# One hybrid layer step: gated SSD, short convolution, projections, final norm

A Trainium2 kernel in Tile, and a series of changes to it. Each change is traced through the code, then its result is given.

The kernel streams weight tiles through `load` and `split`, which cuts each into a float32r high part and a remainder. `product` accumulates three matmuls per block into a PSUM tile of tag `pj`. Vector, scalar and GpSimd instructions turn each projection except `dt` into a convolution input, a gate or a short-convolution term. Generators (`decays`, then one `ssd_group` per head group) emit the state-space work in pieces between projections, passing tiles through the `ssd` pool and the `pss` banks. The output projection is added to the residual in `r`, a final normalisation scales it and the result is stored. The framework tracks every tile access, inserts the semaphore waits, and hands a slot to a new tile only when the old one's accessors are done.

## The inputs

The reference program's inputs, by name, type and shape:

~~~text
x_prompt: float32 [1, 256, 2048]
x_sample: float32 [8, 8, 2048]
state_ssm: float32 [1, 8, 32, 64, 128]
state_conv_ssd: float32 [1, 8, 3, 3072]
state_conv_short: float32 [1, 8, 2, 2048]
norm_w: float32 [1, 2048]
w_in: float32 [1, 2048, 13344]
conv_ssd_w: float32 [1, 4, 3072]
conv_ssd_b: float32 [1, 3072]
dt_bias: float32 [1, 32]
a_log: float32 [1, 32]
d_skip: float32 [1, 32]
ssd_norm_w: float32 [1, 2048]
conv_short_w: float32 [1, 3, 2048]
w_out: float32 [1, 4096, 2048]
final_norm_w: float32 [2048]
~~~

## The kernel

This version passes the check below.

~~~python
from contextlib import ExitStack
import numpy as np
import concourse.bass as bass
import concourse.tile as tile
from concourse import mybir
from concourse._compat import with_exitstack
F32 = mybir.dt.float32
F32R = mybir.dt.float32r
AF = mybir.ActivationFunctionType
ALU = mybir.AluOpType
PSUM = bass.MemoryType.PSUM
DRAM = bass.MemoryType.DRAM
P = 128
DM = 2048
TP = 256
NB = 8
NL = 8
TS = NB * NL
T = TP + TS
KT = DM // P
H = 32
G = 4
HPG = H // G
HD = 64
NS = 128
NXT = 24
NSH = 16
EPS = 1e-6
KH = 8
KQ = 4
PW = TP + 3 + NB * (NL + 3)
CW = PW - 3
SW = TP + 2 + NB * (NL + 2)
SC = SW - 2
V_NW = 0
V_CW = V_NW + KT
V_CB = V_CW + NXT * 4
V_D = V_CB + NXT
V_SN = V_D + NSH
V_SW = V_SN + NSH
V_FN = V_SW + NSH * 3
NV = V_FN + KT
C_ID = 0
C_U = C_ID + P
C_U2 = C_U + P
C_CB = C_U2 + TS
C_L = C_CB + TS
C_L2 = C_L + P
C_BM = C_L2 + TS
C_SX = C_BM + NB
C_SB = C_SX + 2 * P
NC_ = C_SB + 2 * P
NKEEP = C_SX
BETWEEN = (1, 1, 1, 2)
NE = 6
RATE = 3
def schedule():
    out = []
    short = [[(k, j) for k in ("sc", "sv", "sz", "sb")] for j in range(NSH)]
    for g in range(G):
        out += [("B", g), ("C", g)] + [("dt", 0)] * (g == 0)
        out += [("x", HPG // 2 * g + j) for j in range(4)]
        out += [("z", HPG // 2 * g + j) for j in range(4)]
        for _ in range(BETWEEN[g]):
            out += short.pop(0)
    return out + sum(short, [])
@with_exitstack
def hymba_step(ctx: ExitStack, tc: tile.TileContext, A, O):
    nc = tc.nc
    V, S, PE, GP, SP = nc.vector, nc.scalar, nc.tensor, nc.gpsimd, nc.sync
    def pool(name, bufs=1, **kw):
        return ctx.enter_context(tc.tile_pool(name=name, bufs=bufs, **kw))
    cp = pool("const")
    wp = pool("w")
    tp = pool("tmp", 2)
    psj = pool("psj", 3, space=PSUM)
    pss = pool("pss", 4, space=PSUM)
    dr = pool("dram", space=DRAM)
    def sm(name):
        return pss.tile([P, 512], F32, name=name, tag="sm")
    def bc(ap, shape):
        return ap.to_broadcast(shape)
    def win(t, at, *dims):
        v = t[:, at:at + 1]
        return bass.AP(v.tensor, v.offset, [v.ap[0], *[list(d) for d in dims]])
    xpool = ctx.enter_context(tc.tile_pool(name="x", bufs=1, side="right"))
    xh = xpool.tile([P, KT, T], F32R, name="xh")
    xl = xpool.tile([P, KT, T], F32R, name="xl")
    tiles = schedule()
    nin = len(tiles)
    raws, splits = {}, {}
    NTILE = nin + 2 * (DM // P)
    def load(i):
        if i >= NTILE or i in raws:
            return
        got = []
        for hf in range(2):
            r = wp.tile([P, KH, P], F32, name=f"wr{i}_{hf}", tag="wr", bufs=3)
            if i < nin:
                src = A["w_in"][i, :, hf * KH:(hf + 1) * KH, :]
            else:
                d, part = divmod(i - nin, 2)
                k0 = part * KT + hf * KH
                src = A["w_out"][d, :, k0:k0 + KH, :]
            SP.dma_start(r, src)
            got.append(r)
        raws[i] = got
    def split_quarter(i, q):
        r = raws[i][q * KQ // KH][:, (q * KQ) % KH:(q * KQ) % KH + KQ, :]
        h = wp.tile([P, KQ, P], F32R, name=f"wh{i}_{q}", tag="wh", bufs=5)
        l = wp.tile([P, KQ, P], F32R, name=f"wl{i}_{q}", tag="wl", bufs=5)
        S.copy(h, r)
        V.tensor_sub(l, r, h.bitcast(F32))
        return h, l
    def split(i):
        if i >= NTILE or i in splits:
            return
        load(i)
        splits[i] = [split_quarter(i, q) for q in range(KT // KQ)]
    def product(ps, i, hi, lo, start=True, stop=True):
        for k in range(KT):
            h, l = splits[i][k // KQ]
            h, l = h[:, k % KQ, :], l[:, k % KQ, :]
            PE.matmul(ps, h, hi(k), start=start and k == 0, stop=False)
            PE.matmul(ps, l, hi(k), start=False, stop=False)
            PE.matmul(ps, h, lo(k), start=False, stop=stop and k == KT - 1)
        del splits[i], raws[i]
    st = ctx.enter_context(ExitStack())
    sp0 = st.enter_context(tc.tile_pool(name="start", bufs=1))
    xr = sp0.tile([P, KT, T], F32, name="xr")
    vec = cp.tile([P, NV], F32, name="vec")
    S.dma_start(vec, A["vec"])
    for i in range(2):
        raws[i] = [sp0.tile([P, KH, P], F32, name=f"wr{i}_{hf}") for hf in range(2)]
    for q in range(KT // KQ):
        for k in range(q * KQ, (q + 1) * KQ, 2):
            SP.dma_start(xr[:, k:k + 2, :], A["x"][:, k:k + 2, :])
            if k == q * KQ:
                for i in range(2):
                    SP.dma_start(raws[i][k // KH][:, k % KH:k % KH + KQ, :], A["w_in"][i, :, k:k + KQ, :])
    con = cp.tile([P, NKEEP], F32, name="con")
    S.dma_start(con, A["con"][:, :NKEEP])
    con2 = sp0.tile([P, NC_ - NKEEP], F32, name="con2")
    S.dma_start(con2, A["con"][:, NKEEP:])
    hv = cp.tile([H, 2], F32, name="hv")
    S.dma_start(hv, A["hv"])
    cst = cp.tile([P, NXT, NB, 3], F32, name="cst")
    S.dma_start(cst, A["cst"])
    sst = cp.tile([P, NSH, NB, 2], F32, name="sst")
    S.dma_start(sst, A["sst"])
    ident = con[:, C_ID:C_ID + P]
    U = con[:, C_U:C_U + P]
    U2 = con[:TS, C_U2:C_U2 + TS]
    comb = con[:, C_CB:C_CB + TS]
    L1 = con[:, C_L:C_L + P]
    L2 = con[:TS, C_L2:C_L2 + TS]
    bm = con[:TS, C_BM:C_BM + NB]
    sel = cp.tile([P, 4, P], F32R, name="sel")
    cso = cp.tile([P, NXT, NB + 1, 3], F32, name="cso")
    sso = cp.tile([P, NSH, NB + 1, 2], F32, name="sso")
    ones = cp.tile([P, 1], F32, name="ones")
    GP.memset(ones, 1.0)
    epst = cp.tile([P, 1], F32, name="epst")
    GP.memset(epst, EPS)
    pads = []
    for n in range(3):
        t = cp.tile([P, PW], F32, name=f"pad{n}")
        GP.memset(t[:, 0:3], 0.0)
        pads.append(t)
    spads = [t[:, 1:1 + SW] for t in pads]
    sqx = [sp0.tile([P, KQ, T], F32, name=f"sqx{q}") for q in range(4)]
    ps0 = [psj.tile([P, T], F32, name=f"pj{i}", tag="pj") for i in range(2)]
    for q in range(KT // KQ):
        ks = slice(q * KQ, (q + 1) * KQ)
        wq = []
        for i in range(2):
            wq.append(split_quarter(i, q))
        for k in range(q * KQ, (q + 1) * KQ):
            nwk = vec[:, V_NW + k:V_NW + k + 1]
            S.activation(xh[:, k, :], xr[:, k, :], AF.Copy, scale=nwk)
            V.scalar_tensor_tensor(out=xl[:, k, :], in0=xr[:, k, :], scalar=nwk,
                                   in1=xh[:, k, :].bitcast(F32), op0=ALU.mult, op1=ALU.subtract)
        if q < 3:
            GP.tensor_tensor(out=sqx[q], in0=xr[:, ks, :], in1=xr[:, ks, :], op=ALU.mult)
        else:
            S.activation(sqx[q], xr[:, ks, :], AF.Square)
        for k in range(q * KQ, (q + 1) * KQ):
            for i in range(2):
                h, l = wq[i][0][:, k % KQ, :], wq[i][1][:, k % KQ, :]
                PE.matmul(ps0[i], h, xh[:, k, :], start=k == 0, stop=False)
                PE.matmul(ps0[i], l, xh[:, k, :], start=False, stop=False)
                PE.matmul(ps0[i], h, xl[:, k, :], start=False, stop=k == KT - 1)
    acc = sqx[0]
    for q in range(1, 4):
        V.tensor_tensor(out=acc, in0=acc, in1=sqx[q], op=ALU.add)
    TOFF = (0, P, T - P)
    def rstd(accs, width, name):
        p1 = sm(f"{name}s")
        for c, o in enumerate(TOFF):
            for n, a in enumerate(accs):
                PE.matmul(p1[:, c:c + 1], a[:, o:o + P], ones[:, 0:1],
                          start=n == 0, stop=n == len(accs) - 1)
        v = tp.tile([P, 3], F32, name=f"{name}v", tag="rv")
        s = tp.tile([P, 3], F32, name=f"{name}q", tag="rq")
        r = tp.tile([P, 3], F32, name=f"{name}r", tag="rr")
        u = tp.tile([P, 3], F32, name=f"{name}u", tag="ru")
        V.tensor_scalar(out=v, in0=p1[:, 0:3], scalar1=1.0 / width, scalar2=EPS,
                        op0=ALU.mult, op1=ALU.add)
        S.activation(s, v, AF.Sqrt)
        V.reciprocal(r, s)
        V.tensor_tensor(out=u, in0=v, in1=r, op=ALU.mult)
        V.scalar_tensor_tensor(out=u, in0=u, scalar=-0.5, in1=r, op0=ALU.mult, op1=ALU.mult)
        V.scalar_tensor_tensor(out=r, in0=u, scalar=1.5, in1=r, op0=ALU.add, op1=ALU.mult)
        p2 = sm(f"{name}b")
        for c, o in enumerate(TOFF):
            PE.matmul(p2[:, o:o + P], bc(r[:, c:c + 1], [P, P]), ident, start=True, stop=True)
        return p2[:, :T]
    def inproj(i):
        ps = psj.tile([P, T], F32, name=f"pj{i}", tag="pj")
        product(ps, i, lambda k: xh[:, k, :], lambda k: xl[:, k, :])
        return ps
    load(2)
    split(2)
    load(3)
    split(3)
    pdt = inproj(2)
    pr = rstd([acc[:, n, :] for n in range(4)], DM, "rx")
    rb = cp.tile([P, T], F32, name="rb")
    V.tensor_copy(rb, pr)
    rb2 = cp.tile([P, T], F32, name="rb2")
    V.tensor_tensor(out=rb2, in0=rb, in1=pr, op=ALU.mult)
    S.copy(sel.rearrange("p a b -> p (a b)"), con2[:, C_SX - NKEEP:C_SX - NKEEP + 4 * P])
    st.close()
    sst_ = ctx.enter_context(ExitStack())
    ssd = sst_.enter_context(tc.tile_pool(name="ssd", bufs=1, reuse_waits="tile"))
    czs = [ssd.tile([P, NB, P], F32R, name="cz0")]
    GP.memset(czs[0].bitcast(F32), 0.0)
    dt_tok = cp.tile([P, 3, H], F32, name="dt_tok")
    w_tok = cp.tile([P, 3, H], F32, name="w_tok")
    ac_tok = cp.tile([P, 3, H], F32, name="ac_tok")
    dec = cp.tile([P, (NB + 1) * H], F32, name="dec")
    acd = dr.tile([H, T], F32, name="acd")
    CH = ((0, P, P), (P, P, P), (TP, TS, TS))
    def small(name, rows=H, cols=T):
        return ssd.tile([P, 512], F32, name=name, tag="t5", bufs=7)[:rows, :cols]
    def decays():
        v, nv, u, z = small("v"), small("nv"), small("u"), small("z")
        V.tensor_tensor(out=v, in0=pdt[:H, :], in1=rb[:H, :], op=ALU.mult)
        V.tensor_scalar(out=v, in0=v, scalar1=hv[:, 0:1], scalar2=None, op0=ALU.add)
        V.scalar_tensor_tensor(out=nv, in0=v, scalar=-1.0, in1=v, op0=ALU.mult, op1=ALU.min)
        S.activation(u, nv, AF.Exp)
        an = cp.tile([H, 1], F32, name="an")
        S.activation(an, hv[:, 1:2], AF.Exp)
        V.tensor_scalar(out=z, in0=u, scalar1=2.0, scalar2=None, op0=ALU.add)
        V.reciprocal(z, z)
        yield
        V.tensor_tensor(out=z, in0=z, in1=u, op=ALU.mult)
        s, q = small("s"), small("q")
        V.tensor_tensor(out=s, in0=z, in1=z, op=ALU.mult)
        V.tensor_scalar(out=q, in0=s, scalar1=1.0 / 15, scalar2=None, op0=ALU.mult)
        for n in (13, 11, 9, 7, 5, 3):
            V.scalar_tensor_tensor(out=q, in0=q, scalar=1.0 / n, in1=s, op0=ALU.add, op1=ALU.mult)
        V.tensor_scalar(out=z, in0=z, scalar1=2.0, scalar2=None, op0=ALU.mult)
        V.scalar_tensor_tensor(out=q, in0=q, scalar=1.0, in1=z, op0=ALU.add, op1=ALU.mult)
        dtT = small("dtT")
        V.scalar_tensor_tensor(out=dtT, in0=v, scalar=0.0, in1=q, op0=ALU.max, op1=ALU.add)
        laT = small("laT")
        V.tensor_scalar(out=laT, in0=dtT, scalar1=an[:, 0:1], scalar2=-1.0,
                        op0=ALU.mult, op1=ALU.mult)
        yield
        p = sm("tr1")
        la = small("la", P, 3 * H).rearrange("p (c h) -> p c h", h=H)
        for c, (o, n, _) in enumerate(CH):
            PE.transpose(p[:n, c * H:(c + 1) * H], laT[:, o:o + n], ident[:H, :H])
            PE.transpose(p[:n, (3 + c) * H:(4 + c) * H], dtT[:, o:o + n], ident[:H, :H])
        for c, (o, n, _) in enumerate(CH):
            V.tensor_copy(la[:n, c, :], p[:n, c * H:(c + 1) * H])
            V.tensor_copy(dt_tok[:n, c, :], p[:n, (3 + c) * H:(4 + c) * H])
        yield
        pa, pf = sm("pa"), sm("pf")
        for c, (o, n, _) in enumerate(CH):
            PE.matmul(pa[:H, o:o + n], la[:n, c, :], U2 if c == 2 else U, start=True, stop=True)
            PE.matmul(pf[:H, o:o + n], la[:n, c, :], L2 if c == 2 else L1, start=True, stop=True)
        acT, wT = small("acT"), small("wT")
        V.tensor_copy(acT, pa[:H, :T])
        GP.dma_start(acd, acT)
        S.activation(wT, pf[:H, :T], AF.Exp)
        V.tensor_tensor(out=wT, in0=wT, in1=dtT, op=ALU.mult)
        lab = small("lab", TS, NB * H).rearrange("p (b h) -> p b h", h=H)
        V.tensor_tensor(out=lab, in0=bc(la[:TS, 2, :].rearrange("p (o h) -> p o h", o=1), [TS, NB, H]),
                        in1=bc(bm.rearrange("p (b o) -> p b o", o=1), [TS, NB, H]), op=ALU.mult)
        yield
        p, pd = sm("tr2"), sm("pd")
        for c, (o, n, _) in enumerate(CH):
            PE.transpose(p[:n, c * H:(c + 1) * H], acT[:, o:o + n], ident[:H, :H])
            PE.transpose(p[:n, (3 + c) * H:(4 + c) * H], wT[:, o:o + n], ident[:H, :H])
        PE.matmul(pd[:, :NB * H], bc(ones[:TS], [TS, P]), lab.rearrange("p b h -> p (b h)"), start=True, stop=True)
        PE.matmul(pd[:, NB * H:(NB + 1) * H], bc(ones, [P, P]), la[:, 1, :], start=True, stop=True)
        for c, (o, n, _) in enumerate(CH):
            V.tensor_copy(ac_tok[:n, c, :], p[:n, c * H:(c + 1) * H])
            V.tensor_copy(w_tok[:n, c, :], p[:n, (3 + c) * H:(4 + c) * H])
        S.activation(dec, pd[:, :(NB + 1) * H], AF.Exp)
    ysr = cp.tile([P, NSH, T], F32, name="ysr")
    early = cp.tile([P, NE, T], F32, name="early")
    def heads(t, g, n=P):
        return t[:n].rearrange("p (h d) -> p h d", d=HD)
    def perhead(t, n=P):
        return bc(t.rearrange("p (h o) -> p h o", o=1), [n, HPG, HD])
    def conv(ps, ct, out):
        pad = pads[ct[1] % 3]
        idx = ct[0]
        V.tensor_tensor(out=pad[:, 3:3 + TP], in0=ps[:, :TP], in1=rb[:, :TP], op=ALU.mult)
        smp = pad[:, 3 + TP:].rearrange("p (b l) -> p b l", l=NL + 3)
        GP.tensor_copy(smp[:, :, 0:3], cst[:, idx])
        V.tensor_tensor(out=smp[:, :, 3:], in0=ps[:, TP:].rearrange("p (b l) -> p b l", l=NL),
                        in1=rb[:, TP:].rearrange("p (b l) -> p b l", l=NL), op=ALU.mult)
        tail = win(pad, TP, (NL + 3, NB + 1), (1, 3))
        GP.tensor_copy(cso[:, idx], tail)
        a = tp.tile([P, CW], F32, name=f"cv{idx}", tag="cv")
        w = V_CW + 4 * idx
        V.tensor_scalar(out=a, in0=pad[:, 0:CW], scalar1=vec[:, w:w + 1], scalar2=None, op0=ALU.mult)
        for k in range(1, 4):
            V.scalar_tensor_tensor(out=a, in0=pad[:, k:k + CW], scalar=vec[:, w + k:w + k + 1],
                                   in1=a, op0=ALU.mult, op1=ALU.add)
        b = vec[:, V_CB + idx:V_CB + idx + 1]
        S.activation(out[:, :TP], a[:, :TP], AF.Silu, bias=b)
        av = win(a, TP + 3, (NL + 3, NB), (1, NL))
        S.activation(out[:, TP:].rearrange("p (b l) -> p b l", l=NL), av, AF.Silu, bias=b)
    def ssd_group(g, Bt, Ct, xs, zs):
        cz = czs[0]
        hs = slice(HPG * g, HPG * (g + 1))
        Rs = []
        for c, (o, n, _) in enumerate(CH):
            R = ssd.tile([P, HPG, n], F32, name=f"R{c}_{g}", tag=f"R{c}")
            SP.dma_start(R[:n], bc(acd[hs, o:o + n].rearrange("(u h) l -> u h l", u=1), [n, HPG, n]))
            Rs.append(R)
        E = ssd.tile([P, 4, T - P], F32, name=f"E{g}", tag="E")
        av = acd[hs, P:].rearrange("(j u) l -> u j l", u=2)
        for u in range(2):
            SP.dma_start(E[u * HD:(u + 1) * HD], bc(av[u:u + 1], [HD, 4, T - P]))
        hts = {}
        def hload(b):
            if b < NB:
                ht = ssd.tile([P, 512], F32, name=f"ht{g}_{b}", tag="ht", bufs=3)
                SP.dma_start(ht, A["h"][g, :, b, :])
                hts[b] = ht
        def t5(name, dt=F32):
            return ssd.tile([P, 512], dt, name=f"{name}_{g}", tag="t5", bufs=7)
        czv = cz.rearrange("p b m -> p (b m)")
        def blocks(part):
            return win(czv, part * NL, (P + 2 * NL, NB), (1, NL))
        cs = Ct[:, TP:].rearrange("p (b l) -> p b l", l=NL)
        S.copy(blocks(0), cs)
        V.tensor_sub(blocks(1), cs, blocks(0).bitcast(F32))
        p = sm(f"bt{g}")
        for c in range(2):
            PE.transpose(p[:, c * P:(c + 1) * P], Bt[:, c * P:(c + 1) * P], ident)
        PE.transpose(p[:TS, 2 * P:3 * P], Bt[:, TP:], ident)
        Btok = ssd.tile([P, 2 * P], F32, name=f"Btok{g}", tag="Btok")
        S.copy(Btok, p[:, :2 * P])
        bhl = ssd.tile([P, P], F32R, name=f"bhl{g}", tag="bhl")
        S.copy(bhl[:TS], p[:TS, 2 * P:3 * P])
        V.tensor_sub(bhl[TS:], p[:TS, 2 * P:3 * P], bhl[:TS].bitcast(F32))
        hload(0)
        hload(1)
        yield
        p = sm(f"cb{g}")
        CBm = ssd.tile([P, T], F32, name=f"CBm{g}", tag="CBm")
        for c, (o, n, _) in enumerate(CH):
            PE.matmul(p[:n, o:o + n], Bt[:, o:o + n], Ct[:, o:o + n], start=True, stop=True)
        V.tensor_tensor(out=CBm[:, :TP].rearrange("p (c l) -> p c l", c=2),
                        in0=p[:, :TP].rearrange("p (c l) -> p c l", c=2),
                        in1=bc(U.rearrange("p (o l) -> p o l", o=1), [P, 2, P]), op=ALU.mult)
        V.tensor_tensor(out=CBm[:TS, TP:], in0=p[:TS, TP:T], in1=U2, op=ALU.mult)
        yield
        p = sm(f"xt2{g}")
        for j in range(4):
            PE.transpose(p[:TS, j * P:(j + 1) * P], xs[j][:, TP:], ident)
        xdt = [None, None, t5("xdt2")]
        V.tensor_tensor(out=heads(xdt[2], g, TS), in0=heads(p, g, TS),
                        in1=perhead(dt_tok[:TS, 2, hs], TS), op=ALU.mult)
        xw = t5("xw2")
        V.tensor_tensor(out=heads(xw, g, TS), in0=heads(p, g, TS),
                        in1=perhead(w_tok[:TS, 2, hs], TS), op=ALU.mult)
        xhl = ssd.tile([P, 512], F32R, name=f"xhl{g}", tag="xhl")
        S.copy(xhl[:TS], xw[:TS])
        V.tensor_sub(xhl[TS:], xw[:TS], xhl[:TS].bitcast(F32))
        yield
        xst, Bst = [], []
        for q in range(2):
            p = sm(f"xs{g}_{q}")
            PE.matmul(p, sel[:, q, :], xhl, start=True, stop=True)
            x2 = ssd.tile([P, 512], F32R, name=f"xst{g}_{q}", tag=f"xst{q}")
            S.copy(x2, p)
            xst.append(x2)
            p = sm(f"bs{g}_{q}")
            PE.matmul(p[:, :P], sel[:, 2 + q, :], bhl, start=True, stop=True)
            b2 = ssd.tile([P, P], F32R, name=f"Bst{g}_{q}", tag=f"Bst{q}")
            S.copy(b2, p[:, :P])
            Bst.append(b2)
        yield
        h1 = t5("h1")
        for c in range(2):
            p = sm(f"xt{c}_{g}")
            for j in range(4):
                PE.transpose(p[:, j * P:(j + 1) * P], xs[j][:, c * P:(c + 1) * P], ident)
            xdt[c] = t5(f"xdt{c}")
            V.tensor_tensor(out=heads(xdt[c], g), in0=heads(p, g),
                            in1=perhead(dt_tok[:, c, hs]), op=ALU.mult)
            xw = t5(f"xw{c}")
            V.tensor_tensor(out=heads(xw, g), in0=heads(p, g),
                            in1=perhead(w_tok[:, c, hs]), op=ALU.mult)
            yield
            p = sm(f"st{c}_{g}")
            PE.matmul(p, Btok[:, c * P:(c + 1) * P], xw, start=True, stop=True)
            if c == 0:
                S.copy(h1, p)
            else:
                hf = t5("hf")
                GP.tensor_tensor(out=heads(hf, g), in0=heads(h1, g),
                                 in1=perhead(dec[:, NB * H + HPG * g:NB * H + HPG * (g + 1)]), op=ALU.mult)
                V.tensor_tensor(out=hf, in0=hf, in1=p, op=ALU.add)
                GP.dma_start(O["hp"][g], hf)
            yield
        py = pss.tile([P, 512], F32, name=f"py{g}", tag="py", bufs=1)
        ready = {}
        def hsplit(b):
            if b < NB:
                hload(b + 2)
                hh = ssd.tile([P, 512], F32R, name=f"hh{g}_{b}", tag="hh", bufs=2)
                hl = ssd.tile([P, 512], F32R, name=f"hl{g}_{b}", tag="hl", bufs=2)
                S.copy(hh, hts[b])
                V.tensor_sub(hl, hts[b], hh.bitcast(F32))
                ready[b] = hh, hl
        hsplit(0)
        yield
        for b in range(NB):
            hsplit(b + 1)
            ht = hts.pop(b)
            hh, hl = ready.pop(b)
            PE.matmul(py, cz[:, b, :], hh, start=b == 0, stop=False)
            PE.matmul(py, cz[:, b, :], hl, start=False, stop=b == NB - 1)
            p = sm(f"up{g}_{b}")
            q, r = b // 4, 32 * (b % 4)
            PE.matmul(p, Bst[q][r:r + 32, :], xst[q][r:r + 32, :], start=True, stop=True)
            GP.tensor_tensor(out=heads(ht, g), in0=heads(ht, g),
                             in1=perhead(dec[:, b * H + HPG * g:b * H + HPG * (g + 1)]), op=ALU.mult)
            V.tensor_tensor(out=ht, in0=ht, in1=p, op=ALU.add)
            GP.dma_start(O["hs"][g, :, b, :], ht)
            yield
        yo = t5("yo")
        S.copy(yo, py)
        for c, (o, n, _) in enumerate(CH):
            for h in range(HPG):
                at = HPG * g + h
                V.tensor_scalar(out=Rs[c][:n, h, :], in0=Rs[c][:n, h, :],
                                scalar1=ac_tok[:n, c, at:at + 1], scalar2=0.0,
                                op0=ALU.subtract, op1=ALU.min)
            S.activation(Rs[c][:n], Rs[c][:n], AF.Exp)
        S.activation(E, E, AF.Exp)
        yield
        for c, (o, n, _) in enumerate(CH):
            V.tensor_tensor(out=Rs[c][:n], in0=Rs[c][:n],
                            in1=bc(CBm[:n, o:o + n].rearrange("p (u l) -> p u l", u=1), [n, HPG, n]),
                            op=ALU.mult)
        yield
        acc = ssd.tile([P, T], F32, name=f"acc{g}", tag="acc")
        ys = []
        for j in range(4):
            ct = 4 * g + j
            pd = sm(f"pd{g}_{j}")
            for c, (o, n, _) in enumerate(CH):
                for u in range(2):
                    h = 2 * j + u
                    PE.matmul(pd[u * HD:(u + 1) * HD, o:o + n], xdt[c][:n, h * HD:(h + 1) * HD],
                              Rs[c][:n, h, :], start=True, stop=True)
            po = sm(f"po{g}_{j}")
            PE.matmul(po[:, :P], h1[:, j * P:(j + 1) * P], Ct[:, P:2 * P], start=True, stop=True)
            PE.matmul(po[:, P:P + TS], yo[:, j * P:(j + 1) * P], comb, start=True, stop=True)
            t = ssd.tile([P, T - P], F32, name=f"yt{g}_{j}", tag="yt")
            V.tensor_tensor(out=t, in0=po[:, :T - P], in1=E[:, j, :], op=ALU.mult)
            y = ssd.tile([P, T], F32, name=f"y{g}_{j}", tag="y", bufs=2)
            V.scalar_tensor_tensor(out=y, in0=xs[j], scalar=vec[:, V_D + ct:V_D + ct + 1],
                                   in1=pd[:, :T], op0=ALU.mult, op1=ALU.add)
            GP.tensor_tensor(out=y[:, P:], in0=y[:, P:], in1=t, op=ALU.add)
            gy = zs[j]
            V.tensor_tensor(out=gy, in0=y, in1=gy, op=ALU.mult)
            if j == 0:
                S.activation(acc, gy, AF.Square)
            else:
                sq = ssd.tile([P, T], F32, name=f"sq{g}_{j}", tag="sq")
                S.activation(sq, gy, AF.Square)
                GP.tensor_tensor(out=acc, in0=acc, in1=sq, op=ALU.add)
            ys.append(gy)
            yield
        yield
        pr = rstd([acc], 4 * P, f"rg{g}")
        for j in range(4):
            ct = 4 * g + j
            V.scalar_tensor_tensor(out=ysr[:, ct, :], in0=ys[j], scalar=vec[:, V_SN + ct:V_SN + ct + 1],
                                   in1=pr, op0=ALU.mult, op1=ALU.mult)
    held = {}
    ych = ycl = None
    def short(kind, j, ps):
        if kind == "sc":
            t = tp.tile([P, T], F32, name=f"c{j}", tag="sc", bufs=1)
            V.tensor_tensor(out=t, in0=ps, in1=rb2, op=ALU.mult)
            held["c"] = t
        elif kind == "sv":
            pad = spads[j % 3]
            c = held.pop("c")
            smp = pad[:, 2 + TP:].rearrange("p (b l) -> p b l", l=NL + 2)
            V.tensor_tensor(out=pad[:, 2:2 + TP], in0=ps[:, :TP], in1=c[:, :TP], op=ALU.mult)
            GP.tensor_copy(smp[:, :, 0:2], sst[:, j])
            V.tensor_tensor(out=smp[:, :, 2:], in0=ps[:, TP:].rearrange("p (b l) -> p b l", l=NL),
                            in1=c[:, TP:].rearrange("p (b l) -> p b l", l=NL), op=ALU.mult)
            GP.tensor_copy(sso[:, j], win(pad, TP, (NL + 2, NB + 1), (1, 2)))
            a = tp.tile([P, SC], F32, name=f"sa{j}", tag="cv")
            w = V_SW + 3 * j
            V.tensor_scalar(out=a, in0=pad[:, 0:SC], scalar1=vec[:, w:w + 1], scalar2=None, op0=ALU.mult)
            for k in range(1, 3):
                V.scalar_tensor_tensor(out=a, in0=pad[:, k:k + SC], scalar=vec[:, w + k:w + k + 1],
                                       in1=a, op0=ALU.mult, op1=ALU.add)
            held["a"] = a
        elif kind == "sz":
            a = held.pop("a")
            z = tp.tile([P, T], F32, name=f"sz{j}", tag="sz")
            V.tensor_tensor(out=z, in0=ps, in1=rb, op=ALU.mult)
            S.activation(z, z, AF.Silu)
            GP.tensor_tensor(out=z, in0=z, in1=rb, op=ALU.mult)
            GP.tensor_tensor(out=z[:, :TP], in0=z[:, :TP], in1=a[:, :TP], op=ALU.mult)
            av = win(a, TP + 2, (NL + 2, NB), (1, NL))
            zv = z[:, TP:].rearrange("p (b l) -> p b l", l=NL)
            GP.tensor_tensor(out=zv, in0=zv, in1=av, op=ALU.mult)
            held["z"] = z
        else:
            z = held.pop("z")
            if j < NE:
                y = early[:, j, :]
            else:
                y = tp.tile([P, T], F32, name=f"yc{j}", tag="yc")
            V.tensor_tensor(out=y, in0=ps, in1=z, op=ALU.mult)
            if j >= NE:
                S.copy(ych[:, j, :], y)
                V.tensor_sub(ycl[:, j, :], y, ych[:, j, :].bitcast(F32))
    gens = [decays()]
    group = {}
    def advance(n):
        while n and gens:
            try:
                next(gens[0])
                n -= 1
            except StopIteration:
                gens.pop(0)
    for i in [0, 1, *range(3, nin)]:
        kind, idx = tiles[i]
        if i < 2:
            ps = ps0[i]
        else:
            load(i + 2)
            split(i + 1)
            ps = inproj(i)
        if kind in "BC":
            t = ssd.tile([P, T], F32, name=f"{kind}{idx}", tag=kind, bufs=2)
            conv(ps, ((16 if kind == "B" else 20) + idx, i), t)
            group[kind] = t
        elif kind == "x":
            t = ssd.tile([P, T], F32, name=f"x{idx}", tag="xs", bufs=6)
            conv(ps, (idx, i), t)
            group.setdefault("x", []).append(t)
        elif kind == "z":
            if idx % 4 == 0:
                advance(1000)
                zs = []
                gens.append(ssd_group(idx // 4, group["B"], group["C"], group["x"], zs))
                group = {}
            z = ssd.tile([P, T], F32, name=f"z{idx}", tag="z", bufs=4)
            V.tensor_tensor(out=z, in0=ps, in1=rb, op=ALU.mult)
            S.activation(z, z, AF.Silu)
            zs.append(z)
        else:
            short(kind, idx, ps)
            if idx == NE - 1 and kind == "sb":
                advance(1000)
                sst_.close()
                fp = ctx.enter_context(tc.tile_pool(name="fin", bufs=1, reuse_waits="tile"))
                ych = fp.tile([P, NSH, T], F32R, name="ych")
                ycl = fp.tile([P, NSH, T], F32R, name="ycl")
                for n in range(NE):
                    S.copy(ych[:, n, :], early[:, n, :])
                    V.tensor_sub(ycl[:, n, :], early[:, n, :], ych[:, n, :].bitcast(F32))
                GP.dma_start(O["cs"], cso)
        advance(RATE)
    GP.dma_start(O["ss"], sso)
    ysh = xpool.tile([P, NSH, T], F32R, name="ysh", tag="xh")
    ysl = xpool.tile([P, NSH, T], F32R, name="ysl", tag="xl")
    r = fp.tile([P, KT, T], F32, name="res")
    SP.dma_start(r, A["x"])
    for n in range(NSH):
        S.copy(ysh[:, n, :], ysr[:, n, :])
        V.tensor_sub(ysl[:, n, :], ysr[:, n, :], ysh[:, n, :].bitcast(F32))
    acc = fp.tile([P, T], F32, name="acco", tag="acco")
    for d in range(KT):
        i = nin + 2 * d
        ps = psj.tile([P, T], F32, name=f"po{d}", tag="pj")
        load(i + 2)
        split(i + 1)
        product(ps, i, lambda k: ych[:, k, :], lambda k: ycl[:, k, :], stop=False)
        load(i + 3)
        split(i + 2)
        product(ps, i + 1, lambda k: ysh[:, k, :], lambda k: ysl[:, k, :], start=False)
        V.tensor_tensor(out=r[:, d, :], in0=r[:, d, :], in1=ps, op=ALU.add)
        if d == 0:
            S.activation(acc, r[:, d, :], AF.Square)
        else:
            sq = fp.tile([P, T], F32, name=f"sqo{d}", tag="sqo")
            S.activation(sq, r[:, d, :], AF.Square)
            GP.tensor_tensor(out=acc, in0=acc, in1=sq, op=ALU.add)
        S.activation(r[:, d, :], r[:, d, :], AF.Copy, scale=vec[:, V_FN + d:V_FN + d + 1])
    pr = rstd([acc], DM, "rf")
    for c in range(4):
        V.tensor_tensor(out=r[:, 4 * c:4 * c + 4, :], in0=r[:, 4 * c:4 * c + 4, :],
                        in1=bc(pr.rearrange("p (o t) -> p o t", o=1), [P, 4, T]), op=ALU.mult)
        SP.dma_start(O["y"][:, 4 * c:4 * c + 4, :], r[:, 4 * c:4 * c + 4, :])
def constants():
    c = np.zeros((P, NC_), np.float32)
    i = np.arange(P)
    c[:, C_ID:C_ID + P] = np.eye(P)
    c[:, C_U:C_U + P] = i[:, None] <= i[None, :]
    c[:, C_L:C_L + P] = i[:, None] > i[None, :]
    t = np.arange(TS)
    same = t[:, None] // NL == t[None, :] // NL
    c[:TS, C_U2:C_U2 + TS] = same & (t[:, None] <= t[None, :])
    c[:TS, C_L2:C_L2 + TS] = same & (t[:, None] > t[None, :])
    c[:TS, C_BM:C_BM + NB] = t[:, None] // NL == np.arange(NB)[None, :]
    b, part, l = i // 16, i // 8 % 2, i % 8
    c[:, C_CB:C_CB + TS] = (b * NL + l)[:, None] == t[None, :]
    rp, rb, rl = i // TS, i // NL % NB, i % NL
    cb, cpart, cl = i // 32, i // 8 % 4, i % 8
    for q in range(2):
        at = (rb[:, None] == 4 * q + cb[None, :]) & (rl[:, None] == cl[None, :])
        c[:, C_SX + q * P:C_SX + (q + 1) * P] = at & (rp[:, None] == cpart[None, :] % 2)
        c[:, C_SB + q * P:C_SB + (q + 1) * P] = at & (rp[:, None] == cpart[None, :] // 2)
    return c
_OUTS = {"y": (P, KT, T), "hp": (G, P, 512), "cs": (P, NXT, NB + 1, 3), "ss": (P, NSH, NB + 1, 2),
         "hs": (G, P, NB, 512)}
def lay_out(x_prompt, x_sample, state_ssm, state_conv_ssd, state_conv_short, norm_w, w_in, conv_ssd_w,
            conv_ssd_b, dt_bias, a_log, d_skip, ssd_norm_w, conv_short_w, w_out, final_norm_w):
    f = lambda a: np.asarray(a)
    cols = lambda a: f(a).reshape(-1, P).T
    x = np.concatenate([f(x_prompt).reshape(TP, DM), f(x_sample).reshape(TS, DM)]).T
    x = x.reshape(KT, P, T).transpose(1, 0, 2)
    w = f(w_in)[0]
    base = {"z": 0, "x": DM, "B": 2 * DM, "C": 2 * DM + 512}
    o = 2 * DM + 1024 + H
    base |= {"sz": o, "sb": o + DM, "sc": o + 2 * DM, "sv": o + 3 * DM}
    tiles = schedule()
    wi = np.zeros((len(tiles), P, KT, P), w.dtype)
    wk = w.reshape(KT, P, -1).transpose(1, 0, 2)
    for i, (kind, n) in enumerate(tiles):
        if kind == "dt":
            wi[i, :, :, :H] = wk[:, :, o - H:o]
        else:
            c = base[kind] + n * P
            wi[i] = wk[:, :, c:c + P]
    wo = f(w_out)[0].reshape(2, KT, P, KT, P)[::-1]
    wo = wo.transpose(3, 2, 0, 1, 4).reshape(KT, P, 2 * KT, P)
    vec = np.concatenate([
        cols(norm_w),
        f(conv_ssd_w)[0].reshape(4, NXT, P).transpose(2, 1, 0).reshape(P, -1),
        cols(conv_ssd_b),
        cols(np.repeat(f(d_skip).reshape(-1), HD)),
        cols(ssd_norm_w),
        f(conv_short_w)[0].reshape(3, NSH, P).transpose(2, 1, 0).reshape(P, -1),
        cols(final_norm_w),
    ], axis=1)
    hv = np.stack([f(dt_bias).reshape(H), f(a_log).reshape(H)], axis=1)
    cst = f(state_conv_ssd)[0].reshape(NB, 3, NXT, P).transpose(3, 2, 0, 1)
    sst = f(state_conv_short)[0].reshape(NB, 2, NSH, P).transpose(3, 2, 0, 1)
    h = f(state_ssm)[0].reshape(NB, G, 512, NS).transpose(1, 3, 0, 2)
    got = {"x": x, "w_in": wi, "w_out": wo, "vec": vec, "con": constants(), "hv": hv, "cst": cst, "sst": sst, "h": h}
    return {k: np.ascontiguousarray(v) for k, v in got.items()}
def kernel(**inputs):
    import concourse.bacc as bacc
    from concourse.bass_utils import run_bass_kernel_spmd
    arrays = lay_out(**inputs)
    nc = bacc.Bacc("TRN2", target_bir_lowering=False, num_devices=1)
    A = {k: nc.dram_tensor(f"in_{k}", a.shape, mybir.dt.from_np(a.dtype), kind="ExternalInput").ap()
         for k, a in arrays.items()}
    O = {k: nc.dram_tensor(f"out_{k}", s, F32, kind="ExternalOutput").ap() for k, s in _OUTS.items()}
    with tile.TileContext(nc) as tc:
        hymba_step(tc, A, O)
    r = run_bass_kernel_spmd(nc, [{f"in_{k}": a for k, a in arrays.items()}], core_ids=[0])
    got = {k: np.asarray(r.results[0][f"out_{k}"]) for k in _OUTS}
    y = got["y"].transpose(2, 1, 0).reshape(T, DM)
    cs = got["cs"].transpose(2, 3, 1, 0).reshape(NB + 1, 3, NXT * P)
    ss = got["ss"].transpose(2, 3, 1, 0).reshape(NB + 1, 2, NSH * P)
    hp = got["hp"].transpose(0, 2, 1).reshape(1, 1, H, HD, NS)
    hs = got["hs"].transpose(2, 0, 3, 1).reshape(1, NB, H, HD, NS)
    c = np.ascontiguousarray
    return (c(y[:TP].reshape(1, TP, DM)), c(y[TP:].reshape(NB, NL, DM)), c(hp), c(cs[:1][None]), c(ss[:1][None]),
            c(hs), c(cs[1:][None]), c(ss[1:][None]))
~~~

## The check

Each version is built for the chip and then run in the instruction-level simulator with its race detector on. The run must end, and the outputs must be finite and agree with the reference within bounds. A version can fail by a data race (a PSUM bank conflict among them), a semaphore race, a deadlock, NaN or inf, wrong values, a read of memory that it has not written, or a refusal by the build. The simulator fills memory that was never written with NaN and refuses most reads of bytes that still belong to an earlier tile. Tile gives a tile its slot at its first write; tiles of one tag take their slots in the order in which the code first writes them, while other ready work may be reordered; a deadlock over slots is found when the kernel is built.

## Change 1, to the kernel above

~~~diff
--- before.py
+++ after.py
@@ -138,16 +138,17 @@
             if k == q * KQ:
                 for i in range(2):
                     SP.dma_start(raws[i][k // KH][:, k % KH:k % KH + KQ, :], A["w_in"][i, :, k:k + KQ, :])
+    SP.dma_start(vec[:, KT:], A["vec"][:, KT:])
     con = cp.tile([P, NKEEP], F32, name="con")
-    S.dma_start(con, A["con"][:, :NKEEP])
+    SP.dma_start(con, A["con"][:, :NKEEP])
     con2 = sp0.tile([P, NC_ - NKEEP], F32, name="con2")
-    S.dma_start(con2, A["con"][:, NKEEP:])
+    SP.dma_start(con2, A["con"][:, NKEEP:])
     hv = cp.tile([H, 2], F32, name="hv")
-    S.dma_start(hv, A["hv"])
+    SP.dma_start(hv, A["hv"])
     cst = cp.tile([P, NXT, NB, 3], F32, name="cst")
-    S.dma_start(cst, A["cst"])
+    SP.dma_start(cst, A["cst"])
     sst = cp.tile([P, NSH, NB, 2], F32, name="sst")
-    S.dma_start(sst, A["sst"])
+    SP.dma_start(sst, A["sst"])
     ident = con[:, C_ID:C_ID + P]
     U = con[:, C_U:C_U + P]
     U2 = con[:TS, C_U2:C_U2 + TS]
~~~

The `con`, `con2`, `hv`, `cst` and `sst` loads move from the scalar queue to the sync queue, and a second load of `vec[:, KT:]` is added behind the `xr` and weight loads. Two things are to be checked: whether the two loads that write `vec[:, KT:]` are ordered with each other and with its readers, and whether each moved load lands before its tile's first read.

`S.dma_start(vec, A["vec"])` writes all 232 columns of `vec`, and `SP.dma_start(vec[:, KT:], A["vec"][:, KT:])` writes columns 16 to 231 again from the same DRAM columns. Both name one tile, so the framework records a write-after-write edge, and the sync engine waits on the first load's completion semaphore. The Trainium skill's page "DMA: Bandwidth & Descriptors" gives that semaphore as the ordering between two DMAs. `nwk` reads columns 0 to 15, which only the first load writes. Readers from `V_CW` (16) on, `conv` being the first, stand after both loads and wait for the second. The pair is ordered.

`con`, `con2`, `hv`, `cst` and `sst` each own a slot in a one-buffer pool, so their loads wait for no earlier tile. Their first readers are `ident` in `rstd`, the copy into `sel`, `decays`, `GP.tensor_copy(smp[:, :, 0:3], cst[:, idx])` and the `sst` copy in `short`. All stand later and carry a wait on their own tile's load, whichever queue issued it. The `sel` copy precedes `st.close()`, so `con2` still owns its bytes.

Verdict: it passes the check.

Result: the version passed the check.

## Change 2, on top of change 1

~~~diff
--- before.py
+++ after.py
@@ -53,7 +53,7 @@
 NKEEP = C_SX
 BETWEEN = (1, 1, 1, 2)
 NE = 6
-RATE = 3
+TICKS = (5, 10, 15)
 def schedule():
     out = []
     short = [[(k, j) for k in ("sc", "sv", "sz", "sb")] for j in range(NSH)]
@@ -117,8 +117,10 @@
             return
         load(i)
         splits[i] = [split_quarter(i, q) for q in range(KT // KQ)]
-    def product(ps, i, hi, lo, start=True, stop=True):
+    def product(ps, i, hi, lo, start=True, stop=True, tick=None):
         for k in range(KT):
+            if tick and k in TICKS:
+                tick()
             h, l = splits[i][k // KQ]
             h, l = h[:, k % KQ, :], l[:, k % KQ, :]
             PE.matmul(ps, h, hi(k), start=start and k == 0, stop=False)
@@ -129,7 +131,7 @@
     sp0 = st.enter_context(tc.tile_pool(name="start", bufs=1))
     xr = sp0.tile([P, KT, T], F32, name="xr")
     vec = cp.tile([P, NV], F32, name="vec")
-    S.dma_start(vec, A["vec"])
+    S.dma_start(vec[:, :KT], A["vec"][:, :KT])
     for i in range(2):
         raws[i] = [sp0.tile([P, KH, P], F32, name=f"wr{i}_{hf}") for hf in range(2)]
     for q in range(KT // KQ):
@@ -163,6 +165,8 @@
     GP.memset(ones, 1.0)
     epst = cp.tile([P, 1], F32, name="epst")
     GP.memset(epst, EPS)
+    junk = cp.tile([P, 1], F32, name="junk")
+    S.copy(junk, epst)
     pads = []
     for n in range(3):
         t = cp.tile([P, PW], F32, name=f"pad{n}")
@@ -195,7 +199,7 @@
     for q in range(1, 4):
         V.tensor_tensor(out=acc, in0=acc, in1=sqx[q], op=ALU.add)
     TOFF = (0, P, T - P)
-    def rstd(accs, width, name):
+    def rstd(accs, width, name, out):
         p1 = sm(f"{name}s")
         for c, o in enumerate(TOFF):
             for n, a in enumerate(accs):
@@ -212,20 +216,33 @@
         V.tensor_tensor(out=u, in0=v, in1=r, op=ALU.mult)
         V.scalar_tensor_tensor(out=u, in0=u, scalar=-0.5, in1=r, op0=ALU.mult, op1=ALU.mult)
         V.scalar_tensor_tensor(out=r, in0=u, scalar=1.5, in1=r, op0=ALU.add, op1=ALU.mult)
+        yield
+        yield
         p2 = sm(f"{name}b")
         for c, o in enumerate(TOFF):
             PE.matmul(p2[:, o:o + P], bc(r[:, c:c + 1], [P, P]), ident, start=True, stop=True)
-        return p2[:, :T]
+        out.append(p2[:, :T])
     def inproj(i):
         ps = psj.tile([P, T], F32, name=f"pj{i}", tag="pj")
-        product(ps, i, lambda k: xh[:, k, :], lambda k: xl[:, k, :])
+        product(ps, i, lambda k: xh[:, k, :], lambda k: xl[:, k, :], tick=lambda: advance(1))
         return ps
+    gens = []
+    def advance(n):
+        while n and gens:
+            try:
+                next(gens[0])
+                n -= 1
+            except StopIteration:
+                gens.pop(0)
     load(2)
     split(2)
     load(3)
     split(3)
+    pr = []
+    gens.append(rstd([acc[:, n, :] for n in range(4)], DM, "rx", pr))
     pdt = inproj(2)
-    pr = rstd([acc[:, n, :] for n in range(4)], DM, "rx")
+    advance(10)
+    pr = pr[0]
     rb = cp.tile([P, T], F32, name="rb")
     V.tensor_copy(rb, pr)
     rb2 = cp.tile([P, T], F32, name="rb2")
@@ -494,12 +511,13 @@
                 GP.tensor_tensor(out=acc, in0=acc, in1=sq, op=ALU.add)
             ys.append(gy)
             yield
-        yield
-        pr = rstd([acc], 4 * P, f"rg{g}")
+        pr = []
+        yield from rstd([acc], 4 * P, f"rg{g}", pr)
+        yield
         for j in range(4):
             ct = 4 * g + j
             V.scalar_tensor_tensor(out=ysr[:, ct, :], in0=ys[j], scalar=vec[:, V_SN + ct:V_SN + ct + 1],
-                                   in1=pr, op0=ALU.mult, op1=ALU.mult)
+                                   in1=pr[0], op0=ALU.mult, op1=ALU.mult)
     held = {}
     ych = ycl = None
     def short(kind, j, ps):
@@ -544,15 +562,8 @@
             if j >= NE:
                 S.copy(ych[:, j, :], y)
                 V.tensor_sub(ycl[:, j, :], y, ych[:, j, :].bitcast(F32))
-    gens = [decays()]
+    gens.append(decays())
     group = {}
-    def advance(n):
-        while n and gens:
-            try:
-                next(gens[0])
-                n -= 1
-            except StopIteration:
-                gens.pop(0)
     for i in [0, 1, *range(3, nin)]:
         kind, idx = tiles[i]
         if i < 2:
@@ -591,7 +602,6 @@
                     S.copy(ych[:, n, :], early[:, n, :])
                     V.tensor_sub(ycl[:, n, :], early[:, n, :], ych[:, n, :].bitcast(F32))
                 GP.dma_start(O["cs"], cso)
-        advance(RATE)
     GP.dma_start(O["ss"], sso)
     ysh = xpool.tile([P, NSH, T], F32R, name="ysh", tag="xh")
     ysl = xpool.tile([P, NSH, T], F32R, name="ysl", tag="xl")
@@ -611,18 +621,33 @@
         split(i + 2)
         product(ps, i + 1, lambda k: ysh[:, k, :], lambda k: ysl[:, k, :], start=False)
         V.tensor_tensor(out=r[:, d, :], in0=r[:, d, :], in1=ps, op=ALU.add)
+        sq = fp.tile([P, T], F32, name=f"sqo{d}", tag="sqo", bufs=2)
+        S.activation(sq, r[:, d, :], AF.Square)
         if d == 0:
-            S.activation(acc, r[:, d, :], AF.Square)
+            GP.tensor_copy(acc, sq)
+        elif d < KT - 1:
+            GP.tensor_tensor(out=acc, in0=acc, in1=sq, op=ALU.add)
+            S.activation(r[:, d, :], r[:, d, :], AF.Copy, scale=vec[:, V_FN + d:V_FN + d + 1])
+        if d == KT - 2:
+            S.activation(junk, epst, AF.Sqrt)
+    S.activation(r[:, 0, :], r[:, 0, :], AF.Copy, scale=vec[:, V_FN:V_FN + 1])
+    pr = []
+    for _ in rstd([acc, sq], DM, "rf", pr):
+        pass
+    rf = fp.tile([P, T], F32, name="rf")
+    S.copy(rf, pr[0])
+    for d in (0, 1, 3, 4, 6, 7, 9, 10, 12, 13, 15, 2, 5, 8, 11, 14):
+        if d == KT - 1:
+            V.scalar_tensor_tensor(out=r[:, d, :], in0=r[:, d, :], scalar=vec[:, V_FN + d:V_FN + d + 1],
+                                   in1=pr[0], op0=ALU.mult, op1=ALU.mult)
+        elif d % 3 == 2:
+            GP.tensor_tensor(out=r[:, d, :], in0=r[:, d, :], in1=rf, op=ALU.mult)
         else:
-            sq = fp.tile([P, T], F32, name=f"sqo{d}", tag="sqo")
-            S.activation(sq, r[:, d, :], AF.Square)
-            GP.tensor_tensor(out=acc, in0=acc, in1=sq, op=ALU.add)
-        S.activation(r[:, d, :], r[:, d, :], AF.Copy, scale=vec[:, V_FN + d:V_FN + d + 1])
-    pr = rstd([acc], DM, "rf")
-    for c in range(4):
-        V.tensor_tensor(out=r[:, 4 * c:4 * c + 4, :], in0=r[:, 4 * c:4 * c + 4, :],
-                        in1=bc(pr.rearrange("p (o t) -> p o t", o=1), [P, 4, T]), op=ALU.mult)
-        SP.dma_start(O["y"][:, 4 * c:4 * c + 4, :], r[:, 4 * c:4 * c + 4, :])
+            V.tensor_tensor(out=r[:, d, :], in0=r[:, d, :], in1=pr[0], op=ALU.mult)
+    for d in (0, 3, 6, 9, 12):
+        SP.dma_start(O["y"][:, d:d + 2, :], r[:, d:d + 2, :])
+        S.dma_start(O["y"][:, d + 2:d + 3, :], r[:, d + 2:d + 3, :])
+    SP.dma_start(O["y"][:, 15:, :], r[:, 15:, :])
 def constants():
     c = np.zeros((P, NC_), np.float32)
     i = np.arange(P)
~~~

`rstd` becomes a generator, `advance` runs from ticks inside `product`, the `vec` load is narrowed to its first `KT` columns, and the final normalisation and stores are rewritten. Two things are to be checked: whether `pr` is filled by `rstd` before any caller reads `pr[0]`, and whether each block of `r` enters the sum once and is scaled once by `V_FN` and `pr[0]`.

`rstd` has two `yield` lines and then `out.append(p2[:, :T])`, so its third `next` fills the list. `TICKS` has three entries; `inproj(2)` calls `advance(1)` at k = 5, 10 and 15 while that generator is alone in `gens`, so the list is full before `pr = pr[0]`. In `ssd_group`, `yield from` returns only after the append. At the end, `for _ in rstd([acc, sq], DM, "rf", pr):` exhausts the generator. All three readers find an entry.

Block 0's square is copied into `acc`, those of blocks 1 to 14 are added, and block 15's stays in `sq`; `[acc, sq]` are summed by accumulating matmuls. Each `Square` precedes its block's in-place scaling. `V_FN` scales blocks 1 to 14 in the loop, block 0 after it, and block 15 in the fused instruction.

The sixteen-entry tuple names each block once. Five use `rf` on GpSimd, an SBUF copy, because the Trainium skill's page "PSUM — Partial Sum Buffer" denies GpSimd PSUM; eleven read `pr[0]`. The stores cover 5 × 3 + 1 = 16 blocks. The two `vec` loads together cover columns 0 to 231.

Verdict: it passes the check.

Result: the version passed the check.

## Change 3, on top of change 2

~~~diff
--- before.py
+++ after.py
@@ -140,17 +140,16 @@
             if k == q * KQ:
                 for i in range(2):
                     SP.dma_start(raws[i][k // KH][:, k % KH:k % KH + KQ, :], A["w_in"][i, :, k:k + KQ, :])
-    SP.dma_start(vec[:, KT:], A["vec"][:, KT:])
     con = cp.tile([P, NKEEP], F32, name="con")
-    SP.dma_start(con, A["con"][:, :NKEEP])
+    S.dma_start(con, A["con"][:, :NKEEP])
     con2 = sp0.tile([P, NC_ - NKEEP], F32, name="con2")
-    SP.dma_start(con2, A["con"][:, NKEEP:])
+    S.dma_start(con2, A["con"][:, NKEEP:])
     hv = cp.tile([H, 2], F32, name="hv")
-    SP.dma_start(hv, A["hv"])
+    S.dma_start(hv, A["hv"])
     cst = cp.tile([P, NXT, NB, 3], F32, name="cst")
-    SP.dma_start(cst, A["cst"])
+    S.dma_start(cst, A["cst"])
     sst = cp.tile([P, NSH, NB, 2], F32, name="sst")
-    SP.dma_start(sst, A["sst"])
+    S.dma_start(sst, A["sst"])
     ident = con[:, C_ID:C_ID + P]
     U = con[:, C_U:C_U + P]
     U2 = con[:TS, C_U2:C_U2 + TS]
~~~

The sync-queue load of `vec[:, KT:]` is removed, and the loads of `con`, `con2`, `hv`, `cst` and `sst` return to the scalar queue. Two things are to be checked: whether every column of `vec` that `conv`, `short`, `ssd_group` and the final scaling read is written by a remaining load, and whether `con2` lands before `sel` is copied from it and `st` closes.

`NV` is 232, and the only load of `vec` in this code is `S.dma_start(vec[:, :KT], A["vec"][:, :KT])`, which writes columns 0 to 15. The input scaling reads just those, through `nwk`. The main loop then begins with i = 0, a `"B"` tile, and calls `conv` with index 16, so `w = V_CW + 4 * idx` gives 16 + 64 = 80. The first tap instruction takes `scalar1=vec[:, w:w + 1]`, column 80.

No line writes that column. Dependency tracking therefore has no writer to wait for, and the vector engine reads bytes of `vec` that were never filled. The bias at `V_CB` (112), `V_D` (136), `V_SN` (152), `V_SW` (168) and `V_FN` (216) lie in the same unwritten range, but this tap is met before any of their readers. On a chip the tap would be whatever those bytes held, and the convolution would be wrong.

The other place holds: the copy into `sel` reads `con2`, waits for its load's completion semaphore, and stands before `st.close()`.

Verdict: it reads memory that it has not written, or goes out of bounds.

Result: the version read memory that it had not written, or went out of bounds.

~~~text
RuntimeError: Attempt to read data for sbuf tensor vec_81 (id: 9) accessed memory that's uninitialized
~~~

## Change 4, to the kernel above

~~~diff
--- before.py
+++ after.py
@@ -479,21 +479,19 @@
             PE.matmul(po[:, P:P + TS], yo[:, j * P:(j + 1) * P], comb, start=True, stop=True)
             t = ssd.tile([P, T - P], F32, name=f"yt{g}_{j}", tag="yt")
             V.tensor_tensor(out=t, in0=po[:, :T - P], in1=E[:, j, :], op=ALU.mult)
-            y = ssd.tile([P, T], F32, name=f"y{g}_{j}", tag="y", bufs=2)
+            y = ssd.tile([P, T], F32, name=f"y{g}_{j}", tag="y", bufs=4)
             V.scalar_tensor_tensor(out=y, in0=xs[j], scalar=vec[:, V_D + ct:V_D + ct + 1],
                                    in1=pd[:, :T], op0=ALU.mult, op1=ALU.add)
             GP.tensor_tensor(out=y[:, P:], in0=y[:, P:], in1=t, op=ALU.add)
-            gy = zs[j]
-            V.tensor_tensor(out=gy, in0=y, in1=gy, op=ALU.mult)
+            V.tensor_tensor(out=y, in0=y, in1=zs[j], op=ALU.mult)
             if j == 0:
-                S.activation(acc, gy, AF.Square)
+                S.activation(acc, y, AF.Square)
             else:
                 sq = ssd.tile([P, T], F32, name=f"sq{g}_{j}", tag="sq")
-                S.activation(sq, gy, AF.Square)
+                S.activation(sq, y, AF.Square)
                 GP.tensor_tensor(out=acc, in0=acc, in1=sq, op=ALU.add)
-            ys.append(gy)
+            ys.append(y)
             yield
-        yield
         pr = rstd([acc], 4 * P, f"rg{g}")
         for j in range(4):
             ct = 4 * g + j
@@ -503,11 +501,11 @@
     ych = ycl = None
     def short(kind, j, ps):
         if kind == "sc":
-            t = tp.tile([P, T], F32, name=f"c{j}", tag="sc", bufs=1)
+            t = tp.tile([P, T], F32, name=f"c{j}", tag="sc")
             V.tensor_tensor(out=t, in0=ps, in1=rb2, op=ALU.mult)
             held["c"] = t
         elif kind == "sv":
-            pad = spads[j % 3]
+            pad = spads[j % 2]
             c = held.pop("c")
             smp = pad[:, 2 + TP:].rearrange("p (b l) -> p b l", l=NL + 2)
             V.tensor_tensor(out=pad[:, 2:2 + TP], in0=ps[:, :TP], in1=c[:, :TP], op=ALU.mult)
~~~

The gated product is written into `y`, now with four buffers, instead of `zs[j]`; a `yield` goes, tag `sc` takes its pool's two buffers, and `spads` alternates over two pads. Two things are to be checked: whether each `y` keeps its product until `ysr` is written from it, and whether the enlarged `tmp` and `ssd` pools fit in SBUF beside the other open pools.

`ssd_group` writes four `y` tiles per group, j = 0 to 3, into a tag that now has four slots. After `V.tensor_tensor(out=y, in0=y, in1=zs[j], op=ALU.mult)` a tile is read by `Square` and, through `ys.append(y)`, by the write of `ysr`. Its slot passes to the next group only when those accessors are done, so each product survives; this place holds.

Per partition, a `[P, T]` F32 tile takes 1.25 KiB. With two `y` slots the `ssd` tags total 78 KiB: `t5` 14, the three `R` tags 10, `hh` and `hl` 8, `xs` 7.5, `ht` 6, `z` 5, `B` and `C` 5, `cz0` 4, `y` 2.5, the rest 16. Two more `y` slots make it 80.5.

Beside it stay open `x` at 40, `w` at 32, `const` at about 48.6, and `tmp`, which a second `sc` slot raises from about 9.2 to 10.4. These 131 and 80.5 make 211.5 KiB. The Trainium skill's page "SBUF — State Buffer" gives about 208 KiB usable, so `ssd` cannot be placed.

Verdict: the build refuses it.

Result: the version was refused by the build.

~~~text
ValueError: Not enough space for pool "ssd" with 80.5 kb per partition, max_allocated=0 in MemoryType.SB. There was 76.8125 kb per partition left
  Pool allocated at kernel.py:235
  line 690, in kernel: hymba_step(tc, A, O)
~~~

## Change 5, to the kernel above

~~~diff
--- before.py
+++ after.py
@@ -410,7 +410,6 @@
             xw = t5(f"xw{c}")
             V.tensor_tensor(out=heads(xw, g), in0=heads(p, g),
                             in1=perhead(w_tok[:, c, hs]), op=ALU.mult)
-            yield
             p = sm(f"st{c}_{g}")
             PE.matmul(p, Btok[:, c * P:(c + 1) * P], xw, start=True, stop=True)
             if c == 0:
@@ -423,21 +422,13 @@
                 GP.dma_start(O["hp"][g], hf)
             yield
         py = pss.tile([P, 512], F32, name=f"py{g}", tag="py", bufs=1)
-        ready = {}
-        def hsplit(b):
-            if b < NB:
-                hload(b + 2)
-                hh = ssd.tile([P, 512], F32R, name=f"hh{g}_{b}", tag="hh", bufs=2)
-                hl = ssd.tile([P, 512], F32R, name=f"hl{g}_{b}", tag="hl", bufs=2)
-                S.copy(hh, hts[b])
-                V.tensor_sub(hl, hts[b], hh.bitcast(F32))
-                ready[b] = hh, hl
-        hsplit(0)
-        yield
         for b in range(NB):
-            hsplit(b + 1)
+            hload(b + 2)
             ht = hts.pop(b)
-            hh, hl = ready.pop(b)
+            hh = ssd.tile([P, 512], F32R, name=f"hh{g}_{b}", tag="hh", bufs=2)
+            hl = ssd.tile([P, 512], F32R, name=f"hl{g}_{b}", tag="hl", bufs=2)
+            S.copy(hh, ht)
+            V.tensor_sub(hl, ht, hh.bitcast(F32))
             PE.matmul(py, cz[:, b, :], hh, start=b == 0, stop=False)
             PE.matmul(py, cz[:, b, :], hl, start=False, stop=b == NB - 1)
             p = sm(f"up{g}_{b}")
@@ -451,11 +442,9 @@
         yo = t5("yo")
         S.copy(yo, py)
         for c, (o, n, _) in enumerate(CH):
-            for h in range(HPG):
-                at = HPG * g + h
-                V.tensor_scalar(out=Rs[c][:n, h, :], in0=Rs[c][:n, h, :],
-                                scalar1=ac_tok[:n, c, at:at + 1], scalar2=0.0,
-                                op0=ALU.subtract, op1=ALU.min)
+            V.tensor_tensor(out=Rs[c][:n], in0=Rs[c][:n],
+                            in1=bc(ac_tok[:n, c, hs].rearrange("p (h o) -> p h o", o=1), [n, HPG, n]),
+                            op=ALU.subtract)
             S.activation(Rs[c][:n], Rs[c][:n], AF.Exp)
         S.activation(E, E, AF.Exp)
         yield
~~~

The state split moves from `hsplit` into the loop over `b`, some yields go, and the per-head subtract-and-min on `Rs` becomes one broadcast subtraction. Two things are to be checked: whether `hh` and `hl` are taken from `ht` before its in-place update, and whether `Exp` of `Rs` stays finite at every entry, those that `CBm` multiplies by zero included.

`S.copy(hh, ht)` and `V.tensor_sub(hl, ht, hh.bitcast(F32))` stand ahead of the GpSimd multiply that overwrites `ht` in the same trip, and the framework holds that write until both reads finish. `hload(b + 2)` takes the third `ht` slot at b = 0; each later one waits for the tile stored in the trip before. The split sees the incoming state, so this place holds.

For c = 0 and 1, `Rs[c]` holds the cumulative log decay of column l, and `laT` is negative at every token, so that sum falls with l. After the new subtraction, an entry with l below its partition p is a positive sum of `dtT` times `an` over p − l tokens, up to 127 in chunk 0. No line caps it. Fp32 `Exp` overflows above about 88.7, which a mean rate of 0.70 reaches; softplus is already 0.69 at zero, and `an` multiplies it by the exponential of `a_log`.

`S.activation(Rs[c][:n], Rs[c][:n], AF.Exp)` at c = 0 therefore writes inf into `R0` for a head whose mean rate is that high. The zero in `CBm` comes later, and inf times zero is NaN, which the `pd` matmuls would sum over partitions.

Verdict: it produces NaN or inf.

Result: the version produced NaN or inf.

~~~text
NonfiniteError: dt.float32@R0_0_933_set:[[1024, 128], [1, 1024]]_acted has 3709 nonfinite elements, 2.829742431640625%
~~~
